# Start-up rework: small parameter loads moved into the SP step plan, parameter transpose and first key evacuation rescheduled, PE warm-up done with float32r matmuls

A Trainium2 kernel in raw Bass, reviewed for correctness before it was run.

## The reference

~~~python
import math
import jax, jax.numpy as jnp
from jax import lax
import numpy as np
D_MODEL = 1024
BATCH = 1
SEQ = 256
DEPTH = 2
N_MEM = 256
EPS = 1e-6
DA_HEADS = 8
DA_HEAD_DIM = 64
DA_V_DIM = 2 * DA_HEAD_DIM
DA_WIDTH = DA_HEADS * DA_V_DIM
DA_QK_COLS = DA_HEADS * 2 * DA_HEAD_DIM
DA_LAMBDA_STD = 0.1
Q_BLOCK = 128
SSM_EXPAND = 2
SSM_INNER = SSM_EXPAND * D_MODEL
SSM_HEAD_DIM = 64
SSM_HEADS = SSM_INNER // SSM_HEAD_DIM
SSM_GROUPS = 4
SSM_STATE = 128
SSM_CONV = 5
SSM_CHUNK = 128
SSM_BC_COLS = SSM_GROUPS * SSM_STATE
SSM_CONV_CH = SSM_INNER + 2 * SSM_BC_COLS
SSM_DT_COLS = 2 * SSM_HEADS
DT_MIN = 0.001
DT_MAX = 0.1
XA_HEADS = 4
XA_HEAD_DIM = D_MODEL // XA_HEADS
XA_WIDTH = XA_HEADS * XA_HEAD_DIM
N_BRANCH = 3
GATE_COLS = N_BRANCH * D_MODEL
IN_SIZES = (DA_QK_COLS, DA_QK_COLS, DA_WIDTH, SSM_INNER, SSM_CONV_CH, SSM_DT_COLS, XA_WIDTH, GATE_COLS)
IN_COLS = sum(IN_SIZES)
BRANCH_IN = DA_WIDTH + SSM_INNER + XA_WIDTH
FFN_HIDDEN = -(-8 * D_MODEL // (3 * 256)) * 256
kernel_name = "hybrid_diffattn_bimamba2_memxattn_encoder"
def rms_norm(x, g):
    xf = x.astype(jnp.float32)
    y = xf * lax.rsqrt(jnp.mean(xf * xf, axis=-1, keepdims=True) + EPS)
    return (y * g.astype(jnp.float32)).astype(x.dtype)
def split_cols(t, sizes):
    out, off = [], 0
    for s in sizes:
        out.append(t[..., off:off + s])
        off += s
    return out
def alibi_slopes(n_heads):
    start = 2.0 ** (-8.0 / n_heads)
    return np.array([start ** (i + 1) for i in range(n_heads)], dtype=np.float32)
def diff_attention(q, k, v, lam, lambda_init, sub_g):
    b, s_len, h, _, dh = q.shape
    nblk = s_len // Q_BLOCK
    slopes = jnp.asarray(alibi_slopes(h))
    kpos = jnp.arange(s_len)
    qb = jnp.moveaxis((q * (dh ** -0.5)).reshape(b, nblk, Q_BLOCK, h, 2, dh), 1, 0)
    starts = jnp.arange(nblk) * Q_BLOCK
    def block(args):
        qi, start = args
        sc = jnp.einsum('bqhcd,bkhcd->bhcqk', qi, k, preferred_element_type=jnp.float32)
        qpos = start + jnp.arange(Q_BLOCK)
        dist = jnp.abs(qpos[:, None] - kpos[None, :]).astype(jnp.float32)
        sc = sc - slopes[None, :, None, None, None] * dist
        p = jax.nn.softmax(sc, axis=-1)
        attn = p[:, :, 0] - lam * p[:, :, 1]
        return jnp.einsum('bhqk,bkhe->bqhe', attn.astype(v.dtype), v)
    o = lax.map(block, (qb, starts))
    o = jnp.moveaxis(o, 0, 1).reshape(b, s_len, h, 2 * dh)
    o = rms_norm(o, sub_g) * (1.0 - lambda_init)
    return o.reshape(b, s_len, h * 2 * dh)
def segsum_exp(a):
    n = a.shape[-1]
    cs = jnp.cumsum(a, axis=-1)
    diff = cs[..., :, None] - cs[..., None, :]
    mask = jnp.tril(jnp.ones((n, n), dtype=bool))
    return jnp.exp(jnp.where(mask, diff, -jnp.inf))
def ssd_scan(x, dt, A, Bm, Cm):
    f32 = jnp.float32
    b, l, h, p = x.shape
    g, n = Bm.shape[-2:]
    r = h // g
    c = l // SSM_CHUNK
    q_len = SSM_CHUNK
    dtf = dt.astype(f32)
    xdt = (x.astype(f32) * dtf[..., None]).reshape(b, c, q_len, g, r, p)
    a = (dtf * A.astype(f32)).reshape(b, c, q_len, g, r).transpose(0, 1, 3, 4, 2)
    Bc = Bm.astype(f32).reshape(b, c, q_len, g, n)
    Cc = Cm.astype(f32).reshape(b, c, q_len, g, n)
    a_cs = jnp.cumsum(a, axis=-1)
    cb = jnp.einsum('bclgn,bcsgn->bcgls', Cc, Bc)
    m = cb[:, :, :, None] * segsum_exp(a)
    y_diag = jnp.einsum('bcgrls,bcsgrp->bclgrp', m, xdt)
    decay_states = jnp.exp(a_cs[..., -1:] - a_cs).transpose(0, 1, 4, 2, 3)
    states = jnp.einsum('bclgn,bclgrp->bcgrpn', Bc, xdt * decay_states[..., None])
    chunk_decay = jnp.exp(a_cs[..., -1])
    def step(carry, inp):
        st, dec = inp
        return carry * dec[..., None, None] + st, carry
    init = jnp.zeros((b, g, r, p, n), f32)
    _, prev = lax.scan(step, init, (jnp.moveaxis(states, 1, 0), jnp.moveaxis(chunk_decay, 1, 0)))
    prev = jnp.moveaxis(prev, 0, 1)
    decay_out = jnp.exp(a_cs).transpose(0, 1, 4, 2, 3)
    y_off = jnp.einsum('bclgn,bcgrpn->bclgrp', Cc, prev) * decay_out[..., None]
    return (y_diag + y_off).reshape(b, l, h, p).astype(x.dtype)
def mamba2_bidir(z, xbc, dt_raw, conv_w, conv_b, dt_bias, A_log, D_skip, norm_g):
    b, l, ch = xbc.shape
    pad = SSM_CONV // 2
    xbc = lax.conv_general_dilated(xbc, conv_w[:, None, :], window_strides=(1,),
                                   padding=[(pad, pad)], dimension_numbers=('NWC', 'WIO', 'NWC'),
                                   feature_group_count=ch) + conv_b
    xbc = jax.nn.silu(xbc)
    xs, Bm, Cm = split_cols(xbc, (SSM_INNER, SSM_BC_COLS, SSM_BC_COLS))
    xs = xs.reshape(b, l, SSM_HEADS, SSM_HEAD_DIM)
    Bm = Bm.reshape(b, l, SSM_GROUPS, SSM_STATE)
    Cm = Cm.reshape(b, l, SSM_GROUPS, SSM_STATE)
    dt = jax.nn.softplus(dt_raw.reshape(b, l, 2, SSM_HEADS).astype(jnp.float32)
                         + dt_bias.astype(jnp.float32))
    A = -jnp.exp(A_log.astype(jnp.float32))
    y_f = ssd_scan(xs, dt[:, :, 0], A[0], Bm, Cm)
    fl = lambda t: jnp.flip(t, axis=1)
    y_b = fl(ssd_scan(fl(xs), fl(dt[:, :, 1]), A[1], fl(Bm), fl(Cm)))
    y = y_f + y_b + xs * D_skip[:, None]
    y = y.reshape(b, l, SSM_INNER) * jax.nn.silu(z)
    y = rms_norm(y.reshape(b, l, SSM_GROUPS, SSM_INNER // SSM_GROUPS),
                 norm_g.reshape(SSM_GROUPS, SSM_INNER // SSM_GROUPS))
    return y.reshape(b, l, SSM_INNER)
def mem_cross_attention(q, mem_n, w_kv):
    b, m, _ = mem_n.shape
    k, v = split_cols(mem_n @ w_kv, (XA_WIDTH, XA_WIDTH))
    k = k.reshape(b, m, XA_HEADS, XA_HEAD_DIM)
    v = v.reshape(b, m, XA_HEADS, XA_HEAD_DIM)
    sc = jnp.einsum('bqhd,bkhd->bhqk', q * (XA_HEAD_DIM ** -0.5), k, preferred_element_type=jnp.float32)
    p = jax.nn.softmax(sc, axis=-1)
    o = jnp.einsum('bhqk,bkhd->bqhd', p.astype(v.dtype), v)
    return o.reshape(b, q.shape[1], XA_WIDTH)
def setup_inputs(seed: int = 0) -> dict:
    key = jax.random.key(seed)
    ks = jax.random.split(key, 24)
    f32 = jnp.float32
    def nrm(k, shape, scale):
        return jax.random.normal(k, shape, f32) * scale
    def gain(k, shape):
        return 1.0 + 0.02 * jax.random.normal(k, shape, f32)
    res_scale = (2.0 * DEPTH) ** -0.5
    dt0 = jnp.exp(jax.random.uniform(ks[10], (DEPTH, 2, SSM_HEADS), f32, math.log(DT_MIN), math.log(DT_MAX)))
    dt_bias = dt0 + jnp.log(-jnp.expm1(-dt0))
    A_log = jnp.log(jax.random.uniform(ks[11], (DEPTH, 2, SSM_HEADS), f32, 1.0, 16.0))
    return {
        "x": nrm(ks[0], (BATCH, SEQ, D_MODEL), 1.0),
        "mem": nrm(ks[1], (BATCH, N_MEM, D_MODEL), 1.0),
        "mix_norm_g": gain(ks[2], (DEPTH, D_MODEL)),
        "w_in": nrm(ks[3], (DEPTH, D_MODEL, IN_COLS), D_MODEL ** -0.5),
        "da_lambda_q1": nrm(ks[4], (DEPTH, DA_HEAD_DIM), DA_LAMBDA_STD),
        "da_lambda_k1": nrm(ks[5], (DEPTH, DA_HEAD_DIM), DA_LAMBDA_STD),
        "da_lambda_q2": nrm(ks[6], (DEPTH, DA_HEAD_DIM), DA_LAMBDA_STD),
        "da_lambda_k2": nrm(ks[7], (DEPTH, DA_HEAD_DIM), DA_LAMBDA_STD),
        "da_subln_g": gain(ks[8], (DEPTH, DA_V_DIM)),
        "ssm_conv_w": nrm(ks[9], (DEPTH, SSM_CONV, SSM_CONV_CH), SSM_CONV ** -0.5),
        "ssm_conv_b": nrm(ks[12], (DEPTH, SSM_CONV_CH), 0.02),
        "ssm_dt_bias": dt_bias,
        "ssm_A_log": A_log,
        "ssm_D": gain(ks[13], (DEPTH, SSM_HEADS)),
        "ssm_norm_g": gain(ks[14], (DEPTH, SSM_INNER)),
        "mem_norm_g": gain(ks[15], (DEPTH, D_MODEL)),
        "w_mem_kv": nrm(ks[16], (DEPTH, D_MODEL, 2 * XA_WIDTH), D_MODEL ** -0.5),
        "w_branch": nrm(ks[17], (DEPTH, BRANCH_IN, D_MODEL), D_MODEL ** -0.5),
        "w_out": nrm(ks[18], (DEPTH, D_MODEL, D_MODEL), D_MODEL ** -0.5 * res_scale),
        "ffn_norm_g": gain(ks[19], (DEPTH, D_MODEL)),
        "w_ffn_in": nrm(ks[20], (DEPTH, D_MODEL, 2 * FFN_HIDDEN), D_MODEL ** -0.5),
        "w_ffn_out": nrm(ks[21], (DEPTH, FFN_HIDDEN, D_MODEL), FFN_HIDDEN ** -0.5 * res_scale),
        "final_norm_g": gain(ks[22], (D_MODEL,)),
    }
def reference(x, mem, mix_norm_g, w_in, da_lambda_q1, da_lambda_k1, da_lambda_q2, da_lambda_k2,
              da_subln_g, ssm_conv_w, ssm_conv_b, ssm_dt_bias, ssm_A_log, ssm_D, ssm_norm_g,
              mem_norm_g, w_mem_kv, w_branch, w_out, ffn_norm_g, w_ffn_in, w_ffn_out, final_norm_g):
    b, s_len, d = x.shape
    for i in range(DEPTH):
        h = rms_norm(x, mix_norm_g[i])
        proj = h @ w_in[i]
        da_q, da_k, da_v, s_z, s_xbc, s_dt, xa_q, gates = split_cols(proj, IN_SIZES)
        lambda_init = 0.8 - 0.6 * math.exp(-0.3 * i)
        lam = (jnp.exp(jnp.sum(da_lambda_q1[i] * da_lambda_k1[i]).astype(jnp.float32))
               - jnp.exp(jnp.sum(da_lambda_q2[i] * da_lambda_k2[i]).astype(jnp.float32))
               + lambda_init)
        y_da = diff_attention(da_q.reshape(b, s_len, DA_HEADS, 2, DA_HEAD_DIM),
                              da_k.reshape(b, s_len, DA_HEADS, 2, DA_HEAD_DIM),
                              da_v.reshape(b, s_len, DA_HEADS, DA_V_DIM),
                              lam, lambda_init, da_subln_g[i])
        y_ssm = mamba2_bidir(s_z, s_xbc, s_dt, ssm_conv_w[i], ssm_conv_b[i], ssm_dt_bias[i],
                             ssm_A_log[i], ssm_D[i], ssm_norm_g[i])
        y_xa = mem_cross_attention(xa_q.reshape(b, s_len, XA_HEADS, XA_HEAD_DIM),
                                   rms_norm(mem, mem_norm_g[i]), w_mem_kv[i])
        g = jax.nn.sigmoid(gates.astype(jnp.float32)).astype(x.dtype).reshape(b, s_len, N_BRANCH, d)
        wb_da, wb_ssm, wb_xa = split_cols(w_branch[i].T, (DA_WIDTH, SSM_INNER, XA_WIDTH))
        merged = (g[:, :, 0] * (y_da @ wb_da.T)
                  + g[:, :, 1] * (y_ssm @ wb_ssm.T)
                  + g[:, :, 2] * (y_xa @ wb_xa.T))
        x = x + merged @ w_out[i]
        h = rms_norm(x, ffn_norm_g[i])
        gate, up = split_cols(h @ w_ffn_in[i], (FFN_HIDDEN, FFN_HIDDEN))
        x = x + (jax.nn.silu(gate) * up) @ w_ffn_out[i]
    return rms_norm(x, final_norm_g)
_drawn_inputs = setup_inputs
def setup_inputs(seed=0):
    import zlib
    import numpy as np
    out = dict(_drawn_inputs(seed))
    spreads = {}
    factors = {'mix_norm_g': 2.933,
     'da_lambda_q1': 4.346,
     'da_lambda_q2': 2.865,
     'da_lambda_k2': 2.897,
     'da_subln_g': 8.0,
     'ssm_conv_b': 3.437,
     'ssm_D': 200.0,
     'ssm_norm_g': 5.269,
     'mem_norm_g': 8.0,
     'ffn_norm_g': 5.303,
     'final_norm_g': 22.566}
    for name, (base, spread) in spreads.items():
        noise = np.random.default_rng([zlib.crc32(name.encode()), seed]).standard_normal(out[name].shape)
        drawn = base * np.exp(spread * noise) if base else spread * noise
        out[name] = __import__('jax').numpy.asarray(drawn.astype(out[name].dtype))
    for name, factor in factors.items():
        out[name] = (out[name] * factor).astype(out[name].dtype)
    return out
~~~

## The kernel before

This version passed the check below.

Parts that the change does not touch are left out, as marked.

~~~python
import math
from contextlib import ExitStack
import concourse.bass as bass
from concourse import mybir
F32 = mybir.dt.float32
F32R = mybir.dt.float32r
BF16 = mybir.dt.bfloat16
U32 = mybir.dt.uint32
ACT = mybir.ActivationFunctionType
ALU = mybir.AluOpType
AX = mybir.AxisListType
P = 128
D = 1024
T = 256
NT = T // P
KT = D // P
DEPTH = 2
EPS = 1e-6
HEADS, HALF = 8, 4
DH = 64
XH = 4
SH, SG = 32, 4
HPG = SH // SG
INNER = 2 * D
CONV = 5
FFN = 2816
FT = FFN // P
DA_Q, DA_K, DA_V = 0, D, 2 * D
Z0 = 3 * D
XBC0 = Z0 + INNER
DT0 = XBC0 + INNER + 2 * SG * P
XQ0 = DT0 + 2 * SH
GATE0 = XQ0 + D
CONV_T = (INNER + 2 * SG * P) // P
RING = 4
LOOKAHEAD = 3
UT = 2
UC = 512
# ... lines 39 to 42 left out
def layer_groups():
    g = [("mk", 0, 4, "T"), ("mk", 1, 4, "T"), ("mv", 0, 4, "N"), ("mv", 1, 4, "N"), ("dt", 0, 2, "D")]
    g += [("xbc", 4, 4, "T"), ("xq", 0, 4, "T"), ("xbc", 5, 4, "T"), ("xq", 1, 4, "T"), ("xbc", 0, 4, "T")]
    g += [("q", 0, 4, "T"), ("k", 0, 4, "T"), ("v", 0, 4, "N"), ("xbc", 1, 4, "T"), ("q", 1, 4, "T")]
    g += [("k", 1, 4, "T"), ("v", 1, 4, "N"), ("xbc", 2, 4, "T"), ("z", 3, 4, "N"), ("z", 0, 4, "N")]
    g += [("z", 1, 4, "N"), ("gate0", 0, 4, "N"), ("z", 2, 4, "N"), ("br0", 0, 4, "N"), ("xbc", 3, 4, "T")]
    g += [("gate0", 1, 4, "N"), ("br0", 1, 4, "N"), ("gate2", 0, 4, "N"), ("br2", 0, 4, "N"), ("gate2", 1, 4, "N")]
    g += [("br2", 1, 4, "N")]
    g += [("gate1", nb, 4, "N") for nb in range(2)] + [("br1", nb, 8, "N") for nb in range(2)]
    g += [("out", nb, 2, "N") for nb in range(2)] + [("outb", nb, 2, "N") for nb in range(2)]
    g += [("ffn", b, 4, "T" if b == 0 else "C") for b in range(FT // 2)]
    g += [("down", nb, FT // UT, "N") for nb in range(2)]
    return g
GROUPS = layer_groups()
FIRST_UNIT = [sum(x[2] for x in GROUPS[:i]) for i in range(len(GROUPS))]
UNITS = sum(x[2] for x in GROUPS)
NGROUPS = len(GROUPS)
UNIT_GROUP = [i for i, x in enumerate(GROUPS) for _ in range(x[2])]
assert UNITS % RING == 0 and NGROUPS % 2 == 0
GI = {(x[0], x[1]): i for i, x in enumerate(GROUPS)}
N_FFN = FT // 2
LAST_OUT = FIRST_UNIT[GI["outb", 1]] + 1
CONV_ORDER = (4, 5, 0, 1, 2, 3)
DA_BANK = (3, 3, 3, 3)
XS_BANK = (0, 1, 0, 1, 0, 0, 0, 0)
SSM_BANK = (0, 1, 0, 1, 0, 1, 2, 3)
def layer_plan():
    plan = {engine: {} for engine in ("sp", "pe", "act", "dve", "pool")}
    def put(u, engine, kind, i=0):
        plan[engine].setdefault(u, []).append((kind, i))
    def first(kind, b):
        return FIRST_UNIT[GI[kind, b]]
    late = {("q", 0): 1, ("z", 0): 2, ("k", 1): 1, ("z", 2): 1, ("v", 0): 2, ("xbc", 1): 1, ("z", 3): 2}
    for g, (kind, b, units, _) in enumerate(GROUPS):
        if kind == "mk":
            put(FIRST_UNIT[g] + units + (3 if b == 0 else 1), "dve", "mk", g)
        if kind in ("mv", "xq", "q", "k", "v", "xbc", "z", "gate0", "gate1", "gate2"):
            put(FIRST_UNIT[g] + units + late.get((kind, b), 0), "act", "evac", g)
    put(4, "pe", "par_turn")
    put(7, "dve", "params")
    put(13, "sp", "mem_keep")
    put(2, "act", "mem_square", 0)
    put(3, "act", "mem_square", 1)
    put(4, "dve", "mem_stats")
    put(13, "dve", "lam_sum")
    put(14, "act", "lam_exp")
    put(15, "dve", "lam_out")
    put(5, "pe", "mem_row")
    put(6, "dve", "mem_row")
    put(6, "act", "norm_square", 0)
    put(7, "act", "norm_square", 1)
    put(7, "dve", "norm_sum")
    put(8, "act", "norm_root")
    put(8, "dve", "norm_scale")
    for b in range(4):
        put(10 + b, "pe", "norm_turn", b)
        put(11 + b, "act", "norm_high", b)
        put(11 + b, "dve", "norm_low", b)
    u = first("dt", 0) + 2
    put(u, "act", "dt_copy")
    put(u + 1, "pe", "dt_turn")
    put(u + 2, "dve", "dt_in")
    put(u + 3, "act", "dt_exp")
    put(u + 3, "dve", "dt_u")
    put(u + 5, "act", "dt_ln")
    put(u + 5, "dve", "dt_out")
    put(u + 7, "pe", "dt_sums")
    put(u + 8, "dve", "dt_cs")
    put(u + 10, "pe", "cs_turn")
    put(u + 11, "act", "dt_decay")
    put(u + 11, "dve", "dt_wgt")
    put(u + 12, "act", "cs_store")
    put(u + 13, "dve", "cs_base")
    for h in range(XH):
        u = first("xq", 1) + 4 + 3 * h
        put(u, "pe", "xa_scores", h)
        put(u + 1, "dve", "xa_max", h)
        put(u + 2, "act", "xa_exp", h)
        put(u + 3, "dve", "xa_norm", h)
        put(u + 4, "pe", "xa_turn", h)
        put(u + 5, "act", "xa_copy", h)
        put(u + 6, "pe", "xa_values", h)
        put(u + 7, "act", "xa_high", h)
        put(u + 7, "dve", "xa_low", h)
    for h in range(HEADS):
# ... lines 128 to 138 left out
        if j == HALF - 1:
            put(u + 8, "act", "da_root", half)
            put(u + 9, "dve", "da_norm", half)
            for q in range(2):
                at = u + ((11, 13), (11, 15))[half][q]
                put(at, "pe", "da_out", 2 * half + q)
                put(at + 1, "act", "da_high", 2 * half + q)
                put(at + 1, "dve", "da_low", 2 * half + q)
    x = [69 + 3 * i for i in range(4 * SG)]
    u = first("v", 1)
# ... lines 149 to 166 left out
    for i in range(4 * SG):
        put(x[i] - 4, "sp", "rows", i)
        put(x[i] - 3, "act", "forward", i)
        put(x[i] + -2, "dve", "diff", i)
        put(x[i] + 1, "act", "decay_exp", i)
        put(x[i] + 3, "dve", "decay", i)
        put(x[i] + (7 if i == 11 else 6), "pe", "diag", i)
    for r, (turn, split) in enumerate(((47, 48), (52, 53), (53, 54), (55, 56), (59, 61), (61, 63), (61, 63), (61, 64))):
        put(x[0] + turn, "pe", "ssm_turn", r)
        put(x[0] + split, "act", "ssm_high", r)
        put(x[0] + split, "dve", "ssm_low", r)
    for n, b in enumerate(CONV_ORDER):
        u = first("xbc", b) + {4: 4, 5: 4, 0: 5, 1: 5, 2: 7, 3: 4}[b]
        for q in range(4):
            put(u + q, "dve", "conv", 4 * n + q)
        put(u + {4: 6, 5: 5, 0: 3, 1: 5, 2: 6, 3: 6}[b], "act", "conv_silu", n)
        if n >= 2:
            for t in range(NT):
                at = u + {0: [7, 7], 1: [7, 6], 2: [9, 11], 3: [8, 10]}[b][t]
                put(at, "pe", "xs_turn", 2 * b + t)
                put(at + 1, "act", "xs_copy", 2 * b + t)
    u = first("br1", 1)
    put(u + 1, "pe", "mrg_turn", 0)
# ... lines 190 to 223 left out
PLAN = layer_plan()
def pool_splits(u):
    u %= UNITS
    mixing = FIRST_UNIT[GI["xbc", 5]] <= u < FIRST_UNIT[GI["gate1", 1]]
    return u % 2 == 1 and u >= 2 * RING and not mixing
SIDE_USES = [29, 26, 30, 22]
PAR_LOADS, ROW_LOADS = 6, 7
FIN_ACT = 384
def build(nc, x, mem, mix_norm_g, w_in, lq1, lk1, lq2, lk2, subln_g, conv_w, conv_b, dt_bias, A_log, D_skip,
          ssm_norm_g, mem_norm_g, w_mem_kv, w_branch, w_out, ffn_norm_g, w_ffn_in, w_ffn_out, final_norm_g, out,
          side_uses):
    ctx = ExitStack()
    with ctx:
        def sb(name, cols, dtype=F32):
            return ctx.enter_context(nc.sbuf_tensor(name, [P, cols], dtype))
        def sem(name):
            return ctx.enter_context(nc.semaphore(name))
        xN_t = sb("xN", NT * D)
        hHL_t = sb("hHL", KT * 2 * T, F32R)
        with nc.sbuf_tensor("actHf", [P, 32 * T], F32) as actHf:
            pass
        actH_t = sb("actH", 32 * T, F32R)
        with nc.sbuf_tensor("actLf", [P, 32 * T], F32) as actLf:
            pass
        actL_t = sb("actL", 32 * T, F32R)
        raw_t = sb("w_raw", RING * UT * UC)
        wH_t, wL_t = sb("wH", RING * UT * UC, F32R), sb("wL", RING * UT * UC, F32R)
        regA, regB, scr = sb("regA", 6144), sb("regB", 6144), sb("scr", 6400)
        dts = sb("dts", 5 * P)
        aH_t, aL_t = sb("aH", P, F32R), sb("aL", P, F32R)
        par, lp = sb("par", 3 * P), sb("lp", 192)
        rows, lrow = sb("rows", 2 * 160), sb("lrow", 160)
        dist = sb("dist", NT * T, BF16)
        ident = sb("ident", P)
        upR, loR, onesR = (sb(n, P, F32R) for n in ("upR", "loR", "onesR"))
        cs_rows = nc.dram_tensor("cs_rows", (NT, 2 * SH, P), F32, kind="Internal").ap()
        mem_rows = nc.dram_tensor("mem_rows", (P, KT, T), F32, kind="Internal").ap()
        small = sb("small", 96)
        gmem = sb("gmem", 8 * DEPTH)
        junk = sb("junk", UC, BF16)
        slopes = sb("slopes", 2 * P, BF16)
        def v3(ap, n):
            return ap.rearrange("p (a b) -> p a b", a=n)
        xN = v3(xN_t[:, :], NT)
        hHL = hHL_t[:, :].rearrange("p (k s t) -> p k s t", k=KT, s=2)
        hH, hL = hHL[:, :, 0, :], hHL[:, :, 1, :]
        actH, actL = v3(actH_t[:, :], 32), v3(actL_t[:, :], 32)
        raw = raw_t[:, :].rearrange("p (s k c) -> p s k c", s=RING, k=UT)
        wH = wH_t[:, :].rearrange("p (s k c) -> p s k c", s=RING, k=UT)
        wL = wL_t[:, :].rearrange("p (s k c) -> p s k c", s=RING, k=UT)
        DA_A, SSM_A, XA_A, MEM_A, MRG_A = 0, 8, 24, 24, 0
        mkT, mvN, xqT = v3(actHf[:, T * (SSM_A + 8):T * (SSM_A + 16)], KT), v3(regA[:, 2048:4096], NT), v3(regA[:, 4096:6144], KT)
        BT, CT = v3(regA[:, 0:1024], SG), v3(regA[:, 1024:2048], SG)
        xsN = [v3(actHf[:, T * (SSM_A + 4 * g):T * (SSM_A + 4 * g + 4)], NT) for g in range(SG)]
        gain_rows = v3(regB[0:8, 3072:3328], DEPTH)
        memN, mtmp = v3(regA[:, 0:2048], NT), regA[:, 2048:4096]
        memT, keep = v3(regA[:, 0:2048], KT), v3(regA[:, 4096:6144], KT)
        prm, hN = v3(regB[:, 2048:2432], 3), v3(regB[:, 4096:6144], NT)
        qT = [v3(regB[:, 3072 * i:3072 * i + 1024], HALF) for i in range(2)]
        kT = [v3(regB[:, 3072 * i + 1024:3072 * i + 2048], HALF) for i in range(2)]
        vN = [v3(regB[:, 3072 * i + 2048:3072 * i + 3072], NT) for i in range(2)]
        zN, mrg = v3(regB[:, 0:4096], NT), v3(regB[:, 4096:6144], NT)
        rdiag, rstd = v3(regB[:, 2048:2304], NT), regB[:, 2304:2560]
        mdiag, mrow = v3(regB[:, 2560:2816], NT), regB[:, 2816:3072]
        fin = mrg
        squares = [regB[:, UC * i:UC * (i + 1)] for i in range(2 * NT)]
        sc = [scr[:, 1024 * i:1024 * (i + 1)] for i in range(2)]
        attT = v3(scr[:, 2048:2560], NT)
        yN = [v3(actLf[:, T * (SSM_A + 12):T * (SSM_A + 16)], HALF * NT), v3(actLf[:, T * (SSM_A + 8):T * (SSM_A + 12)], HALF * NT)]
        cin = v3(scr[:, 3584:4624], 4)
        xtmp = [v3(actLf[:, T * (SSM_A + 4 * i):T * (SSM_A + 4 * i + 4)], 4) for i in range(2)]
        def conv_tile(n):
            return (BT, CT)[n] if n < 2 else xtmp[n % 2]
        RF = [v3(regA[:, at:at + 512], 4) for at in (2048, 2560, 3072)]
        RB = [v3(regA[:, at:at + 512], 4) for at in range(3584, 5632, 512)]
        cb = [scr[:, 2560:3072], scr[:, 3072:3584]]
        cbprod = v3(regA[:, 4096:5120], SG)
        csT = scr[:, 4624:4752]
        ytmp = scr[:, 0:512]
        xsd = [scr[:, 512:1024], scr[:, 1024:1536]]
        xw = [regA[:, 5632:6144], scr[:, 1536:2048]]
        sg = scr[:, 5120:6144]
        sg1 = [sg, scr[:, 0:1024]]
        hid = scr[:, 0:512]
        gate, gate_corr, up_corr = sg[:, 0:512], sg[:, 512:1024], scr[:, 512:1024]
        gB = scr[:, 1024:2048]
        dtv, aN, cs, eo, wgt = (dts[:, P * i:P * (i + 1)] for i in range(5))
        lnd, dgain = aN, aN[:, 0:NT * SH]
        dt_e, dt_u, dt_x, dt_l, dt_c = (scr[:, P * i:P * (i + 1)] for i in range(5))
        dtT = scr[:, 640:896]
        ones = onesR[:, :].bitcast(F32)
        p_cw, p_cb = lp[:, 0:120], lp[:, 128:152]
        p_mix, p_ffn, p_ssm = lp[:, 152:160], lp[:, 160:168], lp[:, 168:184]
# ... lines 317 to 329 left out
        PS = [ctx.enter_context(nc.psum_tensor(f"PS{i}", [P, 1024], F32)) for i in range(2)]
        SS = ctx.enter_context(nc.psum_tensor("S", [P, 2048], F32))
        S = [SS[:, 512 * i:512 * (i + 1)] for i in range(4)]
        par_in, row_in, x_in, stored = (sem(n) for n in ("par_in", "row_in", "x_in", "stored"))
        mem_in = [sem(f"mem_in{part}") for part in range(4)]
        mem_stored = sem("mem_stored")
# ... lines 336 to 341 left out
        side_free = [sem(f"side_free{i}") for i in range(4)]
        tri_ready, ident_ready, ones_ready = sem("tri_ready"), sem("ident_ready"), sem("ones_ready")
        par_turned, lam_sum, lam_exp = (sem(n) for n in ("par_turned", "lam_sum", "lam_exp"))
        mem_diag, mem_bcast, mem_turned, mem_h, mem_ready, mem_std = (sem(n) for n in (
# ... lines 346 to 387 left out
        def unit_source(lay, g, c):
            kind, b, _, _ = GROUPS[g]
            k = UT * c
            if kind == "mk":
                return cols(w_kv_v, lay, k, UC * b)
            if kind == "mv":
# ... lines 394 to 396 left out
            if kind in ("out", "outb"):
                return cols(w_out_v, lay, k + (4 if kind == "outb" else 0), UC * b)
            if kind.startswith("br"):
                first = {"br0": 0, "br1": 8, "br2": 24}[kind]
# ... lines 401 to 412 left out
        def past_end(lay, u):
            return lay == DEPTH - 1 and u >= UNITS
        def used_after(lay, g):
            return lay * (NGROUPS // 2) + g // 2 + 2
        def wait_full(eng, lay, g):
            u = FIRST_UNIT[g] + GROUPS[g][2] - 1
            eng.wait_ge(unit_used[u % RING], use(lay, u) + 2)
        def wait_evacuated(eng, lay, kind, b):
            g = GI[kind, b]
            eng.wait_ge(psum_free[g % 2], used_after(lay, g))
        def each_step(engine, unit_fn, evac_fn, step_fn):
            u = 0
            while u < UNITS:
                g = UNIT_GROUP[u]
                c = u - FIRST_UNIT[g]
                unit_fn(u, g, c)
                if c == GROUPS[g][2] - 1:
# ... lines 430 to 436 left out
            return 16 * (len(range(i % len(bufs), 4 * SG, len(bufs))) * lay + i // len(bufs) + 1)
        block = ctx.enter_context(nc.Block())
        @block.sync
        def _(sp):
            def load_mem(part):
                q = slice(256 * part, 256 * (part + 1))
                sp.dma_start(memN[:, :, q], mem[0].rearrange("(t p) c -> p t c", p=P)[:, :, q]).then_inc(mem_in[part], 16)
            load_mem(0)
            def load(lay, u):
                if past_end(lay, u):
                    return
                slot = u % RING
                n = use(lay, u)
                g = UNIT_GROUP[u % UNITS]
                c = u % UNITS - FIRST_UNIT[g]
                kind, b = GROUPS[g][:2]
                sp.wait_ge(l_done[slot], n + 1)
                sp.sem_inc(sp_pace, 1)
                if kind == "ffn":
                    dst = raw[:, slot].rearrange("p k (s c) -> p k s c", s=2)
                    for k in range(UT):
                        sp.dma_start(dst[:, k], w_fi_v[lay, :, UT * c + k, :, b * T:(b + 1) * T]
                                     ).then_inc(raw_in[slot], 16)
                elif kind == "dt":
                    dst = raw[:, slot].rearrange("p k c -> p (k c)")[:, 0:256].rearrange("p (k c) -> p k c", k=4)
                    sp.dma_start(dst, w_in_v[lay, :, 4 * c:4 * c + 4, DT0:DT0 + 64]).then_inc(raw_in[slot], 32)
                else:
                    src = unit_source(lay + u // UNITS, g, c)
                    sp.dma_start(raw[:, slot], src).then_inc(raw_in[slot], 32)
            for u in range(LOOKAHEAD):
                load(0, u)
                load_mem(u + 1)
            load(0, LOOKAHEAD)
            sp.dma_start(prm[0:120, 0:DEPTH, :], conv_w.rearrange("l t (c q) -> (t c) l q", q=P)).then_inc(par_in, 16)
            at = 0
            for vec in (conv_b, mix_norm_g, ffn_norm_g, ssm_norm_g):
                src = vec.rearrange("l (c q) -> (l c) q", q=P)
                sp.dma_start(prm[at:at + src.shape[0], 2, :], src).then_inc(par_in, 16)
                at += src.shape[0]
            sp.dma_start(prm[112:114, 2, :], subln_g).then_inc(par_in, 16)
            for i, v in enumerate((lq1, lk1, lq2, lk2)):
                sp.dma_start(scr[:, 2048 + P * i:2048 + P * (i + 1)],
                             v.rearrange("l d -> (l d)").partition_broadcast(P)).then_inc(row_in, 16)
            rows3 = v3(rows[:, :], DEPTH)
            for at, n, v in ((0, 64, dt_bias.rearrange("l a b -> l (a b)")),
                             (64, 64, A_log.rearrange("l a b -> l (a b)")), (128, SH, D_skip)):
                sp.dma_start(rows3[:, :, at:at + n], v.partition_broadcast(P)).then_inc(row_in, 16)
            for lay in range(DEPTH):
                def step(lay, kind, i):
                    if kind == "mem_load" and lay < DEPTH - 1:
                        sp.wait_ge(y_done, 8 * lay + 8)
                        sp.sem_inc(sp_pace, 1)
                        sp.wait_ge(mem_stored, 16)
                        sp.dma_start(memT, mem_rows).then_inc(mem_in[0], 16)
                    elif kind == "mem_keep" and lay == 0:
                        for b in range(4):
                            sp.wait_ge(side_free[b], 2)
                        sp.dma_start(mem_rows, keep).then_inc(mem_stored, 16)
                    elif kind == "rows":
                        g, c, hf = tick(i)
                        if i == 0:
                            sp.wait_ge(cst_stored, 16 * lay + 16)
                            sp.wait_ge(xa_pv, XH * lay + XH)
                        elif i >= len(RF):
                            sp.wait_ge(diff_done, 16 * lay + i - len(RF) + 1)
                        if i == 1:
                            sp.sem_inc(sp_pace, 1)
                            sp.wait_ge(cbdiag_done, lay + 1)
                        elif i >= len(RB):
                            sp.wait_ge(diag_done, 16 * lay + i - len(RB) + 1)
                        sp.sem_inc(sp_pace, 1)
                        q = slice(HPG * g + 4 * hf, HPG * g + 4 * hf + 4)
                        sp.dma_start(RF[i % len(RF)], cs_rows[c, q, :].partition_broadcast(P)
                                     ).then_inc(rowf_in[i % len(RF)], 16)
                        q = slice(SH + HPG * g + 4 * hf, SH + HPG * g + 4 * hf + 4)
                        sp.dma_start(RB[i % len(RB)], cs_rows[c, q, :].partition_broadcast(P)
                                     ).then_inc(rowb_in[i % len(RB)], 16)
                def unit(u, g, c):
                    if lay or u:
                        load(lay, u + LOOKAHEAD)
                each_step("sp", unit, lambda g: None, lambda *s: step(lay, *s))
            sp.wait_ge(hid_ready, N_FFN * DEPTH)
            sp.dma_start(gB, final_norm_g.partition_broadcast(P)).then_inc(fin_in, 16)
            sp.wait_ge(fin_first, 1)
            sp.wait_ge(fin_second, 1)
            sp.dma_start(out[0, 0:P, :], fin[:, 0, :]).then_inc(stored, 16)
            sp.wait_ge(stored, 32)
        @block.tensor
        def _(pe):
            side = [0, 0, 0, 0]
            def take(lay, bank):
                pe.wait_ge(side_free[bank], lay * side_uses[bank] + side[bank] + 1)
                side[bank] += 1
            def mm(o, l, r, first, last):
                return nc.tensor.matmul(o, l, r, start=first, stop=last, skip_group_check=True)
            def turn(dst, src):
                for k in range(2):
                    for t in range(NT):
                        at = T * k + P * t
                        ins = nc.tensor.transpose(dst[:, at:at + P], src(t, k), ident[:, :])
                return ins
            def mem_turn(b):
                pe.wait_ge(side_free[b], 1)
                pe.wait_ge(mem_in[b], 16)
                turn(S[b], lambda t, k: memN[:, t, P * (2 * b + k):P * (2 * b + k + 1)]).then_inc(mem_turned, 1)
            pe.wait_ge(ident_ready, 1)
            pe.wait_ge(gain_in, 16)
            for lay in range(DEPTH):
                ins = nc.tensor.transpose(PS[1][:, 8 * lay:8 * (lay + 1)], gain_rows[:, lay, :], ident[0:8, 0:8])
            ins.then_inc(gain_turned, 1)
            def keep_busy(n):
                for _ in range(n):
                    nc.tensor.transpose(PS[1][:, 512:512 + P], ident[:, :], ident[:, :])
            keep_busy(5)
            mem_turn(0)
            keep_busy(10)
            setup_side = [1, 1, 1, 1]
            def operand(kind):
                if kind in ("mk", "mv"):
                    return actH, actL, MEM_A
                if kind.startswith("br"):
                    return actH, actL, {"br0": DA_A, "br1": SSM_A, "br2": XA_A}[kind]
                if kind == "out":
                    return actH, actL, MRG_A
                if kind == "outb":
                    return actH, actL, MRG_A + 4
                if kind == "down":
                    return actH, actL, 0
                return hH, hL, 0
            def wait_operand(lay, kind, b, c):
                if kind == "mk" and b == 0:
                    pe.wait_ge(mem_ready, 4 * lay + c + 1)
                elif kind == "dt":
                    pe.wait_ge(h_ready, 4 * lay + 2 * c + 2)
                elif kind == "ffn" and b == 0:
                    pe.wait_ge(f_ready, 4 * lay + c + 1)
                elif kind == "br0" and b == 0 and c == 0:
                    pe.wait_ge(da_y, 4 * lay + 4)
                elif kind == "br2" and b == 0 and c == 0:
                    pe.wait_ge(xa_y, XH * lay + XH)
                elif kind == "br1" and b == 0 and c % 2 == 0:
                    pe.wait_ge(ssm_y, 8 * lay + c + 2)
                elif kind == "out" and b == 0:
                    pe.wait_ge(mrg_ready, 4 * lay + c + 1)
                elif kind == "outb" and b == 0:
                    pe.wait_ge(mrg_ready, 4 * lay + c + 3)
                elif kind == "down" and b == 0:
                    pe.wait_ge(hid_ready, N_FFN * lay + c + 1)
            def unit(lay, u, g, c):
                kind, b, units, layout = GROUPS[g]
                slot, pair = u % RING, g % 2
                if kind == "ffn" and b in (1, 2) and c == 0:
                    for bank in (2 * pair, 2 * pair + 1):
                        take(lay, bank)
                dst = PS[pair]
                if c == 0 and kind != "outb":
                    pe.wait_ge(psum_free[pair], lay * (NGROUPS // 2) + g // 2 + 1)
                wait_operand(lay, kind, b, c)
                pe.wait_ge(h_done[slot], use(lay, u) + 1)
                aH_, aL_, a0 = operand(kind)
                first_unit, last_unit = c == 0 and kind != "outb", c == units - 1 and kind != "out"
                if layout == "T":
                    for m in range(4):
                        for kk in range(UT):
# ... lines 601 to 603 left out
                            new = first_unit and kk == 0
                            mm(o, w_h, aH_[:, k, :], new and m % 2 == 0, False)
                            mm(o, w_h, aL_[:, k, :], False, False)
                        if lay == 0 and kind == "mk" and b == 0 and c < 3 and m == 1:
                            mem_turn(c + 1)
                    pe.wait_ge(l_done[slot], use(lay, u) + 2)
                    for m in range(4):
                        for kk in range(UT):
                            w_l = wL[:, slot, kk, P * m:P * (m + 1)]
                            ins = mm(dst[:, T * m:T * (m + 1)], w_l, aH_[:, a0 + UT * c + kk, :], False,
                                     last_unit and kk == UT - 1)
                elif layout == "C":
                    banks = [dst[:, 0:512], dst[:, 512:1024], S[2 * pair], S[2 * pair + 1]]
                    for m in range(4):
                        for kk in range(UT):
                            mm(v3(banks[m], 2), wH[:, slot, kk, P * m:P * (m + 1)], hHL[:, UT * c + kk, :, :],
                               first_unit and kk == 0, False)
                    pe.wait_ge(l_done[slot], use(lay, u) + 2)
                    for m in range(4):
                        for kk in range(UT):
                            ins = mm(banks[m][:, 0:T], wL[:, slot, kk, P * m:P * (m + 1)], hH[:, UT * c + kk, :], False,
                                     last_unit and kk == UT - 1)
                elif kind == "down" and b == 1 and c >= units - 2 and lay == DEPTH - 1:
                    pe.wait_ge(l_done[slot], use(lay, u) + 2)
                    def rows(t, c):
                        slot = (FIRST_UNIT[g] + c) % RING
                        for kk in range(UT):
                            k = a0 + UT * c + kk
                            a_h, a_l = aH_[:, k, P * t:P * (t + 1)], aL_[:, k, P * t:P * (t + 1)]
                            o = dst[:, UC * t:UC * (t + 1)]
                            mm(o, a_h, wH[:, slot, kk, :], False, False)
                            mm(o, a_l, wH[:, slot, kk, :], False, False)
                            ins = mm(o, a_h, wL[:, slot, kk, :], False, c == units - 1 and kk == UT - 1)
                        return ins
                    ins = rows(0, c)
                    if last_unit:
                        ins.then_inc(down_half, 1)
                        rows(1, c - 1)
                        ins = rows(1, c)
                elif layout == "N":
                    for t in range(NT):
                        for kk in range(UT):
# ... lines 646 to 648 left out
                            new = first_unit and kk == 0
                            mm(o, a_h, wH[:, slot, kk, :], new, False)
                            mm(o, a_l, wH[:, slot, kk, :], False, False)
                    pe.wait_ge(l_done[slot], use(lay, u) + 2)
                    for t in range(NT):
                        for kk in range(UT):
                            a_h = aH_[:, a0 + UT * c + kk, P * t:P * (t + 1)]
                            ins = mm(dst[:, UC * t:UC * (t + 1)], a_h, wL[:, slot, kk, :], False,
                                     last_unit and kk == UT - 1)
                else:
# ... lines 659 to 669 left out
            def step(lay, kind, i):
                if kind == "par_turn":
                    if lay == 0:
                        take(lay, 1)
                        pe.wait_ge(par_in, 16 * PAR_LOADS)
                        for k in range(3):
                            n = 114 if k == 2 else 120
# ... lines 677 to 704 left out
                elif kind == "xa_scores":
                    if i == 0:
                        wait_evacuated(pe, lay, "xq", 1)
                        wait_evacuated(pe, lay, "mk", 1)
                    take(lay, i % 2)
                    for t in range(NT):
# ... lines 711 to 789 left out
                elif kind == "dt_sums":
# ... lines 791 to 798 left out
                    mm(S[0][:, P:2 * P], onesR[:, :], aH_t[:, :], True, False)
                    mm(S[0][:, P:2 * P], onesR[:, :], aL_t[:, :], False, True).then_inc(cs_done, 1)
                elif kind == "cs_turn":
                    take(lay, 1)
                    pe.wait_ge(cs_sub, lay + 1)
                    nc.tensor.transpose(S[1][:, 0:P], cs, ident[:, :]).then_inc(cst_turned, 1)
                elif kind == "cb_diag":
                    take(lay, 3)
# ... lines 807 to 819 left out
                elif kind == "off":
# ... lines 821 to 823 left out
                    pe.wait_ge(cb_ready, SG * lay + i // 2 + 1)
                    mm(S[3][:, :], cb[i // 2 % 2][:, P * (2 - c):P * (3 - c)], xw[i % 2], True, True).then_inc(off_done, 1)
                elif kind == "diag":
                    g, c, hf = tick(i)
# ... lines 828 to 852 left out
        def _(act):
# ... lines 854 to 869 left out
            def evac(lay, g):
# ... lines 871 to 873 left out
                if kind in ("xq", "q", "k"):
# ... lines 875 to 877 left out
                    dst = xqT[:, 4 * b:4 * b + 4, :] if kind == "xq" else (qT if kind == "q" else kT)[b]
                    nc.scalar.copy(dst, v3(src[:, :], 4)).then_inc(psum_free[pair], 1)
                elif kind == "v":
                    wait_full(act, lay, g)
                    nc.scalar.copy(vN[b], v3(src[:, :], NT)).then_inc(psum_free[pair], 1)
                elif kind == "mv":
                    act.wait_ge(mem_diag, lay + 1)
# ... lines 885 to 901 left out
                elif kind == "z":
                    act.wait_ge(da_pv, HEADS * lay + HALF) if b < 2 else act.wait_ge(da_sc, HEADS * lay + HEADS)
                    wait_full(act, lay, g)
                    nc.scalar.activation(zN[:, :, UC * b:UC * (b + 1)], v3(src[:, :], NT),
                                         ACT.Silu).then_inc(psum_free[pair], 1)
                elif kind.startswith("gate"):
# ... lines 908 to 911 left out
                    tile = sg1[b] if kind == "gate1" else sg
                    nc.scalar.activation(tile, src[:, :], ACT.Tanh, scale=0.5).then_inc(psum_free[pair], 1)
            def mem_square(t):
                for part in range(4):
# ... lines 916 to 918 left out
            def mem_root():
                act.drain()
                nc.scalar.activation(mr, ms, ACT.Sqrt, bias=eps, scale=1.0 / D).then_inc(mem_std, 1)
            def mem_high(src, b, gain):
                for k in range(2):
                    ins = nc.scalar.activation(actH[:, MEM_A + 2 * b + k, :], src(k), ACT.Copy,
# ... lines 925 to 939 left out
            def step(lay, kind, i):
# ... lines 941 to 947 left out
                elif kind == "lam_exp":
                    if lay == 0:
                        act.wait_ge(row_in, 16 * ROW_LOADS)
                        nc.scalar.activation(rows3[:, :, 64:128], rows3[:, :, 64:128], ACT.Exp)
                        act.wait_ge(lam_sum, 1)
# ... lines 953 to 1065 left out
                elif kind == "dt_copy":
                    g = GI["dt", 0]
                    wait_full(act, lay, g)
                    nc.scalar.copy(dtT, PS[g % 2][:, 0:T]).then_inc(psum_free[g % 2], 1)
                    act.drain().then_inc(dt_copied, 1)
                elif kind == "dt_exp":
# ... lines 1072 to 1135 left out
            nc.scalar.activation(xsum[:, 0:1], eps, ACT.Sqrt)
            act.wait_ge(x_half, 4 * DEPTH + 1)
            square_half(0).then_inc(fin_sq, 1)
            act.wait_ge(fin_bias, 1)
# ... lines 1140 to 1221 left out
        def _(dve):
# ... lines 1223 to 1244 left out
            def gains(g, n, width):
                return g.unsqueeze(2).broadcast_to([P, n, width])
            def params(lay):
                if lay == 0:
                    dve.wait_ge(par_turned, 1)
# ... lines 1250 to 1262 left out
            def mem_factors():
                for t in range(NT):
                    v.tensor_scalar(mdiag[:, t, :], ident[:, :], mr[:, t:t + 1], None, ALU.mult)
                dve.drain().then_inc(mem_diag, 1)
            def mem_split(src, b, g):
                for k in range(2):
                    q = 2 * b + k
# ... lines 1270 to 1336 left out
            def step(lay, kind, i):
# ... lines 1338 to 1345 left out
                elif kind == "lam_sum":
                    if lay == 0:
                        dve.wait_ge(row_in, 16 * ROW_LOADS)
                        lam = scr[:, 2048:2560].rearrange("p (a q c) -> p a q c", a=2, q=2)
                        v.tensor_tensor(v3(scr[:, 4096:4352], 2), lam[:, :, 0, :], lam[:, :, 1, :], ALU.mult)
# ... lines 1351 to 1407 left out
                elif kind == "hid_sum":
# ... lines 1409 to 1411 left out
                    if i == 0:
# ... lines 1413 to 1417 left out
                        dve.drain().then_inc(gate_scaled, 1)
                        v.tensor_copy(hid, PS[pair][:, 512:1024]).then_inc(psum_free[pair], 1)
                        dve.drain()
                    else:
# ... lines 1422 to 1647 left out
            for i, t in enumerate((upR, loR, onesR)):
                v.tensor_copy(t[:, :], scr[:, 2560 + P * i:2560 + P * (i + 1)])
            dve.drain().then_inc(ones_ready, 1)
            v.tensor_scalar(scr[:, 3584:4096], scr[:, 3072:3584], -1.0, None, ALU.mult)
            dve.drain()
# ... lines 1653 to 1668 left out
_INS = ["x", "mem", "mix_norm_g", "w_in", "da_lambda_q1", "da_lambda_k1", "da_lambda_q2", "da_lambda_k2",
        "da_subln_g", "ssm_conv_w", "ssm_conv_b", "ssm_dt_bias", "ssm_A_log", "ssm_D", "ssm_norm_g", "mem_norm_g",
        "w_mem_kv", "w_branch", "w_out", "ffn_norm_g", "w_ffn_in", "w_ffn_out", "final_norm_g"]
def kernel(**inputs):
# ... lines 1673 to 1678 left out
    for name in _INS:
        a = _np.ascontiguousarray(inputs[name])
        arrays[f"in_{name}_dram"] = a
        args.append(nc.dram_tensor(f"in_{name}_dram", a.shape, _mybir.dt.from_np(a.dtype), kind="ExternalInput").ap())
    o = nc.dram_tensor("out_0_dram", (1, T, D), _mybir.dt.float32, kind="ExternalOutput").ap()
# ... lines 1684 to 1687 left out
~~~

## The change

The change takes the thirteen small parameter DMAs off the front of the SP stream and spreads them over units 3 to 9 of layer 0, so that the first weight tiles are not queued behind them. The parameter transpose and its evacuation move later to match, and the first memory-key evacuation moves one unit earlier, right after the row factor it needs. The PE warm-up now uses real 256-column float32r matmuls on constant tiles instead of transposes, with the two triangular masks placed side by side in one tensor to serve as the moving operand.

~~~diff
--- before.py
+++ after.py
@@ -72,24 +72,26 @@
         plan[engine].setdefault(u, []).append((kind, i))
     def first(kind, b):
         return FIRST_UNIT[GI[kind, b]]
     late = {("q", 0): 1, ("z", 0): 2, ("k", 1): 1, ("z", 2): 1, ("v", 0): 2, ("xbc", 1): 1, ("z", 3): 2}
+    put(6, "dve", "mem_row")
     for g, (kind, b, units, _) in enumerate(GROUPS):
         if kind == "mk":
-            put(FIRST_UNIT[g] + units + (3 if b == 0 else 1), "dve", "mk", g)
+            put(FIRST_UNIT[g] + units + (2 if b == 0 else 1), "dve", "mk", g)
         if kind in ("mv", "xq", "q", "k", "v", "xbc", "z", "gate0", "gate1", "gate2"):
             put(FIRST_UNIT[g] + units + late.get((kind, b), 0), "act", "evac", g)
-    put(4, "pe", "par_turn")
-    put(7, "dve", "params")
+    for i in range(7):
+        put(3 + i, "sp", "small_load", i)
+    put(8, "pe", "par_turn")
+    put(9, "dve", "params")
     put(13, "sp", "mem_keep")
     put(2, "act", "mem_square", 0)
     put(3, "act", "mem_square", 1)
     put(4, "dve", "mem_stats")
     put(13, "dve", "lam_sum")
     put(14, "act", "lam_exp")
     put(15, "dve", "lam_out")
     put(5, "pe", "mem_row")
-    put(6, "dve", "mem_row")
     put(6, "act", "norm_square", 0)
     put(7, "act", "norm_square", 1)
     put(7, "dve", "norm_sum")
     put(8, "act", "norm_root")
@@ -254,9 +256,10 @@
         par, lp = sb("par", 3 * P), sb("lp", 192)
         rows, lrow = sb("rows", 2 * 160), sb("lrow", 160)
         dist = sb("dist", NT * T, BF16)
         ident = sb("ident", P)
-        upR, loR, onesR = (sb(n, P, F32R) for n in ("upR", "loR", "onesR"))
+        tri2 = sb("tri2", 2 * P, F32R)
+        upR, loR, onesR = tri2[:, 0:P], tri2[:, P:2 * P], sb("onesR", P, F32R)
         cs_rows = nc.dram_tensor("cs_rows", (NT, 2 * SH, P), F32, kind="Internal").ap()
         mem_rows = nc.dram_tensor("mem_rows", (P, KT, T), F32, kind="Internal").ap()
         small = sb("small", 96)
         gmem = sb("gmem", 8 * DEPTH)
@@ -466,29 +469,46 @@
             for u in range(LOOKAHEAD):
                 load(0, u)
                 load_mem(u + 1)
             load(0, LOOKAHEAD)
-            sp.dma_start(prm[0:120, 0:DEPTH, :], conv_w.rearrange("l t (c q) -> (t c) l q", q=P)).then_inc(par_in, 16)
-            at = 0
-            for vec in (conv_b, mix_norm_g, ffn_norm_g, ssm_norm_g):
+            vec_at = [0]
+            for vec in (conv_b, mix_norm_g, ffn_norm_g):
+                vec_at.append(vec_at[-1] + DEPTH * (vec.shape[1] // P))
+            rows3 = v3(rows[:, :], DEPTH)
+            def vector_load(j):
+                vec = (conv_b, mix_norm_g, ffn_norm_g, ssm_norm_g)[j]
                 src = vec.rearrange("l (c q) -> (l c) q", q=P)
-                sp.dma_start(prm[at:at + src.shape[0], 2, :], src).then_inc(par_in, 16)
-                at += src.shape[0]
-            sp.dma_start(prm[112:114, 2, :], subln_g).then_inc(par_in, 16)
-            for i, v in enumerate((lq1, lk1, lq2, lk2)):
-                sp.dma_start(scr[:, 2048 + P * i:2048 + P * (i + 1)],
-                             v.rearrange("l d -> (l d)").partition_broadcast(P)).then_inc(row_in, 16)
-            rows3 = v3(rows[:, :], DEPTH)
-            for at, n, v in ((0, 64, dt_bias.rearrange("l a b -> l (a b)")),
-                             (64, 64, A_log.rearrange("l a b -> l (a b)")), (128, SH, D_skip)):
-                sp.dma_start(rows3[:, :, at:at + n], v.partition_broadcast(P)).then_inc(row_in, 16)
+                sp.dma_start(prm[vec_at[j]:vec_at[j] + src.shape[0], 2, :], src).then_inc(par_in, 16)
+            def small_load(i):
+                if i == 0:
+                    sp.dma_start(prm[0:120, 0:DEPTH, :], conv_w.rearrange("l t (c q) -> (t c) l q", q=P)
+                                 ).then_inc(par_in, 16)
+                    vector_load(0)
+                elif i == 1:
+                    vector_load(1)
+                    vector_load(2)
+                elif i == 2:
+                    vector_load(3)
+                    sp.dma_start(prm[112:114, 2, :], subln_g).then_inc(par_in, 16)
+                elif i < 5:
+                    for j in range(2 * i - 6, 2 * i - 4):
+                        sp.dma_start(scr[:, 2048 + P * j:2048 + P * (j + 1)],
+                                     (lq1, lk1, lq2, lk2)[j].rearrange("l d -> (l d)").partition_broadcast(P)
+                                     ).then_inc(row_in, 16)
+                else:
+                    for at, n, v in (((0, 64, dt_bias.rearrange("l a b -> l (a b)")),
+                                      (64, 64, A_log.rearrange("l a b -> l (a b)"))) if i == 5 else ((128, SH, D_skip),)):
+                        sp.dma_start(rows3[:, :, at:at + n], v.partition_broadcast(P)).then_inc(row_in, 16)
             for lay in range(DEPTH):
                 def step(lay, kind, i):
                     if kind == "mem_load" and lay < DEPTH - 1:
                         sp.wait_ge(y_done, 8 * lay + 8)
                         sp.sem_inc(sp_pace, 1)
                         sp.wait_ge(mem_stored, 16)
                         sp.dma_start(memT, mem_rows).then_inc(mem_in[0], 16)
+                    elif kind == "small_load":
+                        if lay == 0:
+                            small_load(i)
                     elif kind == "mem_keep" and lay == 0:
                         for b in range(4):
                             sp.wait_ge(side_free[b], 2)
                         sp.dma_start(mem_rows, keep).then_inc(mem_stored, 16)
@@ -545,12 +565,12 @@
                 ins = nc.tensor.transpose(PS[1][:, 8 * lay:8 * (lay + 1)], gain_rows[:, lay, :], ident[0:8, 0:8])
             ins.then_inc(gain_turned, 1)
             def keep_busy(n):
                 for _ in range(n):
-                    nc.tensor.transpose(PS[1][:, 512:512 + P], ident[:, :], ident[:, :])
-            keep_busy(5)
+                    mm(PS[1][:, 512:512 + 2 * P], onesR[:, :], tri2[:, :], True, True)
             mem_turn(0)
-            keep_busy(10)
+            pe.wait_ge(ones_ready, 1)
+            keep_busy(12)
             setup_side = [1, 1, 1, 1]
             def operand(kind):
                 if kind in ("mk", "mv"):
                     return actH, actL, MEM_A
~~~

## The check

The check is the build for the chip, then a run in the instruction-level simulator with its race detector on. The run must end, and the outputs must be finite and agree with the reference within bounds. The ways it can end:

A. it passes
B. a data race: two accesses to the same memory (SBUF, PSUM or DRAM) that nothing orders, a PSUM bank conflict among them
C. a semaphore race: a wait that different increments can meet, or an increment or clear that is not ordered with a wait and can change what the wait sees
D. deadlock or hang: instructions wait on each other for ever, whether the build finds the cycle, the simulator stops, or the run times out
E. NaN or inf turns up in an output or on the way
F. wrong values: finite, but they differ from the reference by more than the check allows
G. a read of memory that was never written or still holds another tile's data, or an access out of bounds
H. the build refuses the kernel: no space, an operand or instruction that the hardware rules do not allow, or a check of the builder such as low-precision accumulation
I. the chip stops the program with an error

## The review, before the run

**Load counts.** `small_load` 0, 1 and 2 each issue two DMAs on `par_in`: conv_w and vector 0, vectors 1 and 2, vector 3 and subln. That is 6, equal to `PAR_LOADS`. Steps 3 and 4 issue two lambda vectors each, step 5 two row loads and step 6 one. That is 7, equal to `ROW_LOADS`. `lay == 0` guards them. Both waits ask for the full total, so no partial count can satisfy them.

**Offsets.** `vec_at` becomes [0, 48, 64, 80], and ssm_norm_g fills rows 80 to 112. subln follows at 112:114, so the 114 and 120 rows read by `par_turn` are all written.

**SP progress.** SP step 5 comes after `load(0, 8)`, which needs `l_done[0]` from unit 4. PE waits on `par_in` only after unit 8, so there is no cycle. The `row_in` loads finish issuing at SP 9 and are first awaited at DVE 13.

**prm lifetime.** `prm` is regB[2048:2432], now live until PE step 8 instead of 4. `rdiag` starts at the same column and `rstd` at 2304, inside it, so an early write to them would race. The pre-mix norm appears to go through `hN` at regB[4096:6144], with rdiag/rstd serving the FFN norm. `mdiag` and `mrow` start at 2560, and `squares` end at 2048. The body of `norm_scale` is not shown, so some doubt remains. scr[2048:2560] was already reserved from start-up until `lam_sum`.

**Bank S[1].** `par_turn` still takes bank 1 once. PE `mem_row` at 5 cannot use that bank. In the old order PE would have waited there for DVE `params` at 7, while DVE was stuck in `mem_row` at 6. The sequence therefore stays mem_turn(1), par_turn, later users, and the counts in `SIDE_USES` are unchanged.

**params after norm_scale.** `params` moves from DVE 7 to 9, behind `norm_scale` at 8. The old chain norm_scale → norm_turn → norm_high therefore no longer covers `p_mix`. Another chain does. Unit 10 is even, so `pool_splits` is false and DVE splits it after step 9. PE unit 10 waits on that `l_done`, PE `norm_turn` 0 follows in step 10, and ACT `norm_high` 0 comes after the transpose. The same holds in layer 1.

**mem_row and mk in one unit.** `put(6, "dve", "mem_row")` now precedes the group loop, so at unit 6 `mem_row` runs before `mk` 0. `mk` waits for PE unit 3, which is already past. The read of `mrow` by the same engine needs a wait or an explicit drain. The old version had only the unit 7 weight split between the two, so a drain very likely sits in one of the two steps. This is the place that deserves the least trust. At unit 9, `mk` 1 runs before `params`, and PE has what it needs for both.

**mkT target.** In layer 1, mkT covers actH tiles 16 to 24, which overlap the `down` operand of layer 0. `wait_full` on group 0 of layer 1 puts the write after those matmuls in PE order.

**Warm-up.** `mm` is defined before `keep_busy`. Both operands are F32R and written by `v.tensor_copy` into F32R views. The drain carrying `ones_ready` follows, and PE waits for it. The output is PS[1][:, 512:768], 256 fp32 inside the second bank, away from the gain transposes in columns 0 to 15. Nobody reads it, and the first real group clears the bank with its start flag.

**Deadlock on ones_ready.** The increment sits in DVE top-level code, ahead of what must be the main loop. PE has already issued the gain transposes and `mem_turn(0)`. `mem_turn` 1 to 3 happen inside PE units 0 to 2, so DVE would deadlock only if it consumed those before building the masks. Its setup gives no reason to.

**Types.** `upR` and `loR` are now access patterns rather than tensors. Slicing them again with `[:, :]` works, as `S[1][:, 0:P]` does. Their total SBUF size is unchanged.

Chances: A 83%, B 7%, C 1%, D 4%, E 1%, F 2%, G 1%, H 1%, I 0%.

Forecast: A

## The result

The version failed with a data race.

~~~text
RaceCondition: Single-core race (core 0)
READ(lp) without proper synchronization with prior op WRITE(lp) which is DVE instruction #46, but this READ is only synchronized with DVE instructions through #37.
Prior Instruction I-14103 : DVE TensorCopy out=[dt.float32@lp_set+152:[[192, 128], [1, 8]]] in=[dt.float32@par_set+304:[[384, 128], [1, 8]]] 
Current Instruction I-11072 : ACT Activation wait:S[norm_turned]>=1 out=[dt.float32r@hHL_set:[[4096, 128], [1, 256]]] in=[dt.float32@S_set:[[2048, 128], [1, 256]], 0, dt.float32@lp_set+152:[[192, 128], [1, 1]], 0] func=ActivationFunctionType.Copy 
~~~

## The repair

A later version passed the same check. Against the failing version:

~~~diff
--- before.py
+++ after.py
@@ -75,20 +75,20 @@
     late = {("q", 0): 1, ("z", 0): 2, ("k", 1): 1, ("z", 2): 1, ("v", 0): 2, ("xbc", 1): 1, ("z", 3): 2}
     put(6, "dve", "mem_row")
     for g, (kind, b, units, _) in enumerate(GROUPS):
         if kind == "mk":
             put(FIRST_UNIT[g] + units + (2 if b == 0 else 1), "dve", "mk", g)
         if kind in ("mv", "xq", "q", "k", "v", "xbc", "z", "gate0", "gate1", "gate2"):
             put(FIRST_UNIT[g] + units + late.get((kind, b), 0), "act", "evac", g)
     for i in range(7):
         put(3 + i, "sp", "small_load", i)
-    put(8, "pe", "par_turn")
-    put(9, "dve", "params")
+    put(7, "pe", "par_turn")
+    put(8, "dve", "params")
     put(13, "sp", "mem_keep")
     put(2, "act", "mem_square", 0)
     put(3, "act", "mem_square", 1)
     put(4, "dve", "mem_stats")
     put(13, "dve", "lam_sum")
     put(14, "act", "lam_exp")
     put(15, "dve", "lam_out")
     put(5, "pe", "mem_row")
     put(6, "act", "norm_square", 0)
~~~

## Why

The message names the two accesses. The reader is an ACT activation whose scale operand is `lp_set+152`. `p_mix` is `lp[:, 152:160]`, so this is the first mix-norm gain. It reads `S_set` at offset 0, which is bank S[0], writes `hHL_set` at offset 0 and waits for `norm_turned>=1`. That is `norm_high` 0 of layer 0.

The writer copies eight columns from `par_set+304` to `lp+152`. 304 is 2 * 128 + 48, and 48 is DEPTH * CONV_T = 2 * 24. These are the mix_norm_g rows of layer 0, placed after conv_b. The copy belongs to `params` on DVE.

Before the change the plan had `put(7, "dve", "params")` and `put(8, "dve", "norm_scale")`. DVE wrote the gains and then did `norm_scale`. PE `norm_turn` 0 depends on that scaled result, and ACT `norm_high` 0 waits for PE. One signal sent after `norm_scale` therefore also covered `params`. No separate signal from `params` to the reader is named, since the reader's only listed wait is `norm_turned`.

The change put `params` at DVE 9, behind `norm_scale` at 8. The loop over groups also puts `mk` 1 at DVE 4 + 4 + 1 = 9, ahead of `params`. The path DVE → PE → ACT now ends before the gain copy. The detector states this as DVE #37 being covered and #46 not.

Neither of two nearby orders helps:
- `par_turn` precedes `norm_turn` 0 on PE, but that orders PE's transposes with the reader, not the later DVE copies.
- `par_turn` does `take(lay, 1)`, while the reader's source is bank S[0]. The handover of bank 1 therefore does not bind this read.

The repair line that matters is `put(8, "dve", "params")`. `put` appends to a list, and this line stands above `put(8, "dve", "norm_scale")`. In step 8 the gains are therefore written before `norm_scale`, and the old path covers them again. This cures the race rather than hiding it, because the write again comes before the signal that leads to the read.

`put(7, "pe", "par_turn")` keeps the producer of `params` one unit ahead of it. It adds no edge from the gain write to ACT. Whether moving `params` alone would pass is not run.

The SP `small_load` steps, the float32r warm-up, `tri2` and the earlier `mk` 0 are unchanged by the repair, and the repaired version passed. They are not the cause of this race. The later loads do explain why `par_turn` and `params` had been moved back in the plan.

Not settled: the bodies of `norm_scale`, `norm_turn` and the DVE weight split are left out. Whether #37 is the end of `norm_scale` or an early weight split cannot be read off the message. It is certain only that no path from DVE past #37 reached the read.

## On a chip

It could do harm: the page "Trainium Architecture — The Big Picture" says that engines run in parallel and synchronize only through semaphores, and that unsynced concurrent access to the same memory is a real hazard. If ACT reached `norm_high` 0 before DVE finished the gain copy, the high part of the first slice of the layer 0 hidden state would be scaled by whatever `lp` held. The plan puts the copy in DVE step 9 and the read in ACT step 11, so it might often come out right; how often is not run.

## The review in hindsight

The review found the exact place: "The old chain norm_scale → norm_turn → norm_high therefore no longer covers `p_mix`." It then closed the suspicion with "Unit 10 is even, so `pool_splits` is false and DVE splits it after step 9."

The first half can be read from `pool_splits`. The second half was assumed. No printed line says in which step DVE issues the split of unit 10, and it may run ahead of its unit number. The detector shows that this substitute path does not cover the copy. The sentence "The same holds in layer 1" rested on the same assumption.

What is printed was enough to keep the doubt open. `put(9, "dve", "params")` stands behind `put(8, "dve", "norm_scale")`, the reader is `norm_high`, and `par_turn` uses bank 1. No printed line orders `params` before `norm_high`. An order that was explicit had been replaced by one resting on left-out code, so this deserved the least trust, rather than the `mem_row` and `mk` pair. B at 7% was too low for it.

The load counts, `vec_at` offsets and warm-up analysis stand: the repair leaves those lines unchanged and passed.

## What to carry to other kernels

When a step is moved later in one engine's plan, list everything it writes and find, for each reader on another engine, the signal that covered the write. A signal sent by a neighbouring step covers only what stands before it in that engine's order, so moving a write past its neighbour drops the cover without touching any wait. A replacement path through another semaphore counts only if the incrementing instruction is shown to be the write itself or to come after it.
